# Transformer layers: mixed attention, product-key expert routing, modulated attention and feed-forward blocks

A Trainium2 kernel in Tile, and a series of changes to it. Each change is traced through the code, then its result is given.

The kernel holds the residual `X` in SBUF as eight blocks of 128 features by 256 tokens. Each `Stream` brings in weight pieces and `load_split` cuts them into high and low parts, so that `mm3` forms a product from three matmuls into PSUM. `layer1_mix` projects queries, keys and values for three attention branches (`d`, `b`, `m`), normalises the heads through `project`, runs `attend` on each branch, and writes the split results into blocks 0 to 2, 3 to 5 and 6 to 7 of `yh` and `yl` for the output projection. Expert routing and two modulated attention and feed-forward blocks follow. Tile derives waits from tile accesses, and once all slots of a tag are held, a further tile of that tag waits until an earlier one has had its last access.

## The inputs

The reference program's inputs, by name, type and shape:

~~~text
x: float32 [1, 256, 1024]
mem: float32 [1, 256, 1024]
g_mix: float32 [1, 1024]
w_in: float32 [1, 1024, 2560]
qg_dil: float32 [1, 64]
kg_dil: float32 [1, 64]
qg_moba: float32 [1, 64]
kg_moba: float32 [1, 64]
qg_mem: float32 [1, 64]
kg_mem: float32 [1, 64]
g_memtok: float32 [1, 1024]
w_mem_kv: float32 [1, 1024, 512]
og_dil: float32 [1, 384]
og_moba: float32 [1, 384]
og_mem: float32 [1, 256]
w_out: float32 [1, 1024, 1024]
g_ffn: float32 [1, 1024]
w_peer_q: float32 [1, 1024, 2048]
peer_subkeys_1: float32 [1, 8, 128, 128]
peer_subkeys_2: float32 [1, 8, 128, 128]
peer_u: float32 [1, 16384, 1024]
peer_v: float32 [1, 16384, 1024]
c_2: float32 [1, 1024]
positions_2: int32 [1, 256]
g_mix_2: float32 [2, 1024]
w_ada_2: float32 [2, 1024, 6144]
b_ada_2: float32 [2, 6144]
w_in_2: float32 [2, 1024, 6824]
b_fox_f_2: float32 [2, 8]
g_mla_q_2: float32 [2, 384]
w_mla_uq_2: float32 [2, 384, 768]
g_mla_kv_2: float32 [2, 256]
w_mla_ukv_2: float32 [2, 256, 1024]
w_o_fox_2: float32 [2, 512, 1024]
w_o_mla_2: float32 [2, 512, 1024]
w_o_sb_2: float32 [2, 512, 1024]
w_out_2: float32 [2, 1024, 1024]
g_ffn_2: float32 [2, 1024]
w_ffn_gate_2: float32 [2, 1024, 2816]
w_ffn_up_2: float32 [2, 1024, 2816]
w_ffn_down_2: float32 [2, 2816, 1024]
g_final_2: float32 [1024]
~~~

## The kernel

This version passes the check below. Parts that the changes do not touch are left out, as marked.

~~~python
import math
from contextlib import ExitStack
import numpy as np
import concourse.bass as bass
import concourse.tile as tile
from concourse import mybir
from concourse._compat import with_exitstack
F32 = mybir.dt.float32
F32R = mybir.dt.float32r
I32 = mybir.dt.int32
U32 = mybir.dt.uint32
AF = mybir.ActivationFunctionType
OP = mybir.AluOpType
PSUM = bass.MemoryType.PSUM
P = 128
T = 256
D = 1024
DT = 8
EPS = 1e-6
BIG = -1.0e30
NEXP = 128
NTOP = 16
PH = 8
FF = 22
DEPTH_2 = 2
SPLIT = 96
NX = T + 2
NEARLY = 7
COLS = {}
def _col(name, n):
    COLS[name] = (sum(w for _, w in COLS.values()), n)
for _n, _w in (
    ("g_mix", 8), ("og", 8), ("g_ffn", 8), ("g_memtok", 8),
    ("qd", 1), ("kd", 1), ("qb", 1), ("kb", 1), ("qm", 1), ("km", 1),
    ("g_mix2_0", 8), ("g_mix2_1", 8), ("g_ffn2_0", 8), ("g_ffn2_1", 8),
    ("g_mq_0", 3), ("g_mq_1", 3), ("g_mkv_0", 2), ("g_mkv_1", 2),
    ("b_ada_0", 48), ("b_ada_1", 48), ("b_fox_0", 1), ("b_fox_1", 1),
    ("g_final", 8), ("inv", 1), ("sgn", 1),
):
    _col(_n, _w)
NCOLS = sum(w for _, w in COLS.values())
class Stream:
    def __init__(self, k, src, chunk=1024):
        self.k, self.src, self.chunk = k, src, chunk
        self.width = src.shape[0] // P
        self.cur = None
    def get(self, col, n):
        c = col // self.chunk
        if self.cur != c:
            lo = c * self.chunk
            w = min(self.chunk, self.width - lo)
            piece = self.src[lo * P:(lo + w) * P].rearrange("(p c) -> p c", p=P)
            self.h, self.l = self.k.load_split(piece, w)
            self.cur = c
        o = col - c * self.chunk
        return self.h[:, o:o + n], self.l[:, o:o + n]
class Rms:
    def __init__(self, k, width, ones, n, ss=None, pre=True):
        self.k, self.width, self.ones, self.n, self.i = k, width, ones, n, 0
        self.pre = pre and n > 2 and ones is not None
        self.ss = k.psN.tile([P, T], F32, tag="ss", name="ss") if ss is None else ss
    def add(self, ap):
        nc, tmp, i, n = self.k.nc, self.k.tmp, self.i, self.n
        self.i += 1
        if self.pre and i == 0:
            self.acc = tmp.tile([P, T], F32, tag="sa", name="sa", bufs=1)
            nc.scalar.activation(self.acc, ap, AF.Square)
            return
        sq = tmp.tile([P, T], F32, tag="sq", name="sq", bufs=2)
        nc.scalar.activation(sq, ap, AF.Square)
        if self.pre and i < n - 1:
            nc.gpsimd.tensor_tensor(self.acc, self.acc, sq, OP.add)
            return
        if self.pre:
            self.last = sq
        else:
            nc.tensor.matmul(self.ss, self.ones, sq, start=i == 0, stop=i == n - 1)
    def finish(self, tag="nr", rows=P):
        nc, tmp = self.k.nc, self.k.tmp
        if self.pre:
            nc.tensor.matmul(self.ss, self.ones, self.acc, start=True, stop=False)
            nc.tensor.matmul(self.ss, self.ones, self.last, start=False, stop=True)
        y = tmp.tile([P, T], F32, tag="ny", name="ny", bufs=2)
        a = tmp.tile([P, T], F32, tag="na", name="na", bufs=2)
        full = tmp.tile([P, T], F32, tag=tag, name="nr", bufs=2)
        ss, y, a, r = (t[:rows] for t in (self.ss, y, a, full))
        nc.scalar.activation(y, ss, AF.Ln, scale=1.0 / self.width, bias=self.k.eps[:rows])
        nc.scalar.activation(y, y, AF.Exp, scale=-0.5)
        nc.vector.scalar_tensor_tensor(a, ss, self.width * EPS, y, OP.add, OP.mult)
        nc.vector.scalar_tensor_tensor(a, a, -0.5 / self.width, y, OP.mult, OP.mult)
        nc.vector.scalar_tensor_tensor(r, a, 1.5, y, OP.add, OP.mult)
        return full
class Norm:
    def __init__(self, k, pool, x, a, sh=None, ss=None, pre=True):
        self.k, self.x, self.a, self.sh = k, x, a, sh
        nc = k.nc
        self.rms = Rms(k, D, k.ones, DT, ss, pre)
        self.xh = pool.tile([P, DT, NX], F32R, tag="xh", name="xh")
        self.xl = pool.tile([P, DT, NX], F32R, tag="xl", name="xl")
        self.n = T if sh is None else NX
        if sh is not None:
            wide = sh.unsqueeze(2).to_broadcast([P, DT, 2])
            nc.vector.tensor_copy(self.xh[:, :, T:NX], wide)
            nc.vector.tensor_tensor(self.xl[:, :, T:NX], wide, self.xh[:, :, T:NX].bitcast(F32), OP.subtract)
    def add(self, i):
        k, nc = self.k, self.k.nc
        x, a, h = self.x[:, i], self.a[:, i:i + 1], self.xh[:, i, 0:T]
        nc.scalar.activation(h, x, AF.Copy, scale=a)
        nc.vector.scalar_tensor_tensor(self.xl[:, i, 0:T], x, a, h.bitcast(F32), OP.mult, OP.subtract)
        self.rms.add(self.x[:, i])
    def finish(self):
        self.r = self.rms.finish("nrx")
    def early(self, s, m):
        k = self.k
        if m < 3:
            ps = k.psA.tile([P, 512], F32, tag="mt", name="mt")
        else:
            pool, tag = (k.psO, "po") if m == 3 else (k.psS, "s") if m < 6 else (k.psT, "tp")
            ps = pool.tile([P, 512], F32, tag=tag, name="mt")
        for i in range(DT):
            wh, wl = s.get((m * DT + i) * P, P)
            k.mm3(ps[:, :self.n], wh, wl, self.xh[:, i, :self.n], self.xl[:, i, :self.n], i == 0, i == DT - 1)
        return ps
    def head(self, s, n, at):
        out = []
        for m in range(n):
            if m == at:
                self.finish()
            out.append(self.early(s, m))
        return out
    def fix(self, ps, out):
        nc = self.k.nc
        nc.vector.tensor_tensor(out, ps[:, 0:T], self.r, OP.mult)
        if self.sh is not None:
            nc.vector.tensor_scalar(out, out, ps[:, T:T + 1], None, OP.add)
        return out
    def fixed(self, early, uh, ul):
        out = [self.k.tmp.tile([P, T], F32, tag="fx", name="fx", bufs=NEARLY) for _ in early]
        self.fix(early[0], out[0])
        self.full(uh, ul)
        for e, o in zip(early[1:], out[1:]):
            self.fix(e, o)
        return out
    def full(self, uh, ul):
        k, nc = self.k, self.k.nc
        for i in range(DT):
            u = k.tmp.tile([P, T], F32, tag="u", name="u", bufs=2)
            nc.vector.scalar_tensor_tensor(u, self.x[:, i], self.a[:, i:i + 1], self.r, OP.mult, OP.mult)
            if self.sh is None:
                last = k.split(uh[:, i], ul[:, i], u)
            else:
                b = self.sh[:, i:i + 1]
                nc.scalar.activation(uh[:, i], u, AF.Identity, bias=b)
                last = nc.vector.scalar_tensor_tensor(ul[:, i], u, b, uh[:, i].bitcast(F32), OP.add, OP.subtract)
        return last.ins
class Ada:
    def __init__(self, k, l, cond):
        self.k, self.l, self.cond, self.i, self.wait = k, l, cond, 0, None
    def step(self, w):
        k, i = self.k, self.i
        self.flush()
        if i == 48:
            return False
        t = w[i % len(w)]
        with k.tc.issue_after(k.last_load):
            k.nc.sync.dma_start(t, k.a[f"ada_{self.l}"][i * P:(i + 1) * P])
        self.wait, self.i = (t, i), i + 1
        return True
    def flush(self):
        k, nc, mod = self.k, self.k.nc, self.k.mod[self.l]
        if self.wait is None:
            return
        (t, i), self.wait = self.wait, None
        with k.tc.issue_after(k.last_low):
            nc.vector.scalar_tensor_tensor(t, t, 1.0, self.cond, OP.mult, OP.mult, accum_out=mod[:, i:i + 1])
        if i == 47:
            nc.vector.tensor_add(mod, mod, k.gains(f"b_ada_{self.l}"))
class Final:
    def __init__(self, k, pool):
        self.k = k
        self.rms = Rms(k, D, k.ones, DT)
        self.xa = pool.tile([P, DT, T], F32, name="xa")
    def add(self, i):
        k = self.k
        k.nc.vector.tensor_scalar(self.xa[:, i], k.X[:, i], k.col("g_final", i), None, OP.mult)
        self.rms.add(k.X[:, i])
    def finish(self):
        self.r = self.rms.finish()
class Kern:
    def __init__(self, tc, a, dbg=None):
        self.tc, self.nc, self.a, self.dbg = tc, tc.nc, a, dbg
    def pool(self, ctx, name, bufs=1, psum=False, side="left"):
        kw = dict(name=name, bufs=bufs, reuse_waits="tile", side=side)
        if psum:
            kw["space"] = PSUM
        return ctx.enter_context(self.tc.tile_pool(**kw))
    def load_split(self, src, w):
        nc = self.nc
        raw = self.wp.tile([P, 1024], F32, tag="raw", name="raw", bufs=4)
        self.last_load = nc.sync.dma_start(raw[:, :w], src).ins
        h = self.wp.tile([P, 1024], F32R, tag="wh", name="wh", bufs=3)
        nc.scalar.activation(h[:, :w], raw[:, :w], AF.Copy)
        l = self.wp.tile([P, 1024], F32R, tag="wl", name="wl", bufs=3)
        c = w * 3 // 4
        self.last_low = nc.vector.tensor_sub(l[:, :c], raw[:, :c], h[:, :c].bitcast(F32)).ins
        nc.gpsimd.tensor_tensor(l[:, c:w], raw[:, c:w], h[:, c:w].bitcast(F32), OP.subtract)
        return h, l
    def col(self, name, i=0, rows=slice(0, P)):
        o, _ = COLS[name]
        return self.cols[rows, o + i:o + i + 1]
    def mm3(self, out, wh, wl, xh, xl, start, stop):
        mm = self.nc.tensor.matmul
        mm(out, wh, xh, start=start, stop=False)
        mm(out, wh, xl, start=False, stop=False)
        mm(out, wl, xh, start=False, stop=stop)
    def mtile(self, s, m, nk, xh, xl, base=0):
        ps = self.psA.tile([P, T], F32, tag="mt", name="mt")
        for k in range(nk):
            wh, wl = s.get((base + m * nk + k) * P, P)
            self.mm3(ps, wh, wl, xh[:, k], xl[:, k], k == 0, k == nk - 1)
        return ps
    def vproj(self, s, nk, n, xh, xl, v, base=0):
        nc = self.nc
        ps = [self.psA.tile([P, 512], F32, tag="mt", name="vt") for _ in range(2)]
# ... lines 225 to 233 left out
        nc.vector.tensor_copy(v[:, 1], ps[1][:, :n])
    def split(self, h, l, src):
        nc = self.nc
        nc.scalar.activation(h, src, AF.Copy)
        return nc.vector.tensor_sub(l, src, h.bitcast(F32))
    def norm_split(self, xs, r, gain, hs, ls):
        nc = self.nc
        for i, x in enumerate(xs):
            u = self.tmp.tile([P, T], F32, tag="u", name="u", bufs=2)
            nc.vector.scalar_tensor_tensor(u, x, gain(i), r, OP.mult, OP.mult)
            self.split(hs[:, i], ls[:, i], u)
    def attn(self, q, k, v, vc, out, prow, bias, scale):
        nc = self.nc
        s = self.psS.tile([P, 512], F32, tag="s", name="s")
        p = self.tmp.tile([P, 512], F32, tag="p", name="p", bufs=3)
        st = self.tmp.tile([P, 4], F32, tag="st", name="st", bufs=3)
        if bias is not None:
            sl = (slice(0, P), slice(P, 3 * P))
            nc.tensor.matmul(s[:, sl[0]], q[:, 0:P], k[:, 0:P], start=True, stop=True)
            nc.tensor.matmul(s[:, sl[1]], q[:, P:T], k, start=True, stop=True)
            for i in range(2):
                nc.vector.tensor_tensor_reduce(p[:, sl[i]], s[:, sl[i]], bias[:, sl[i]], -scale, 3.0e38,
                                               OP.add, OP.min, st[:, i:i + 1])
                nc.scalar.activation(p[:, sl[i]], p[:, sl[i]], AF.Exp, bias=st[:, i:i + 1], scale=-1.0,
                                     accum_out=st[:, 2 + i:3 + i])
            blk = ((0, 0), (0, 1), (1, 1))
        else:
            sl = (slice(0, T), slice(T, 2 * T))
            for i in range(2):
                nc.tensor.matmul(s[:, sl[i]], q[:, i * P:i * P + P], k, start=True, stop=True)
            nc.vector.reduce_max(st[:, 0:2], s.rearrange("p (i k) -> p i k", i=2), axis=mybir.AxisListType.X)
            nc.vector.tensor_scalar(st[:, 0:2], st[:, 0:2], -scale, None, OP.mult)
            for i in range(2):
                nc.scalar.activation(p[:, sl[i]], s[:, sl[i]], AF.Exp, bias=st[:, i:i + 1], scale=scale,
                                     accum_out=st[:, 2 + i:3 + i])
            blk = ((0, 0), (0, 1), (1, 0), (1, 1))
        rd = self.tmp.tile([P, 2], F32, tag="rd", name="rd", bufs=3)
# ... lines 271 to 273 left out
        tp = self.psT.tile([P, 512], F32, tag="tp", name="tp")
        for j, (kb, qb) in enumerate(blk):
            lo = sl[qb].start + kb * P
            nc.tensor.transpose(tp[:, j * P:j * P + P], p[:, lo:lo + P], self.ident)
        n = len(blk) * P
        pt = self.tmp.tile([P, 512], F32, tag="pt", name="pt", bufs=2)
        nc.scalar.copy(pt[:, :n], tp[:, :n])
        o = out[prow:prow + 64]
        nc.tensor.matmul(o, v[:, 0, vc], pt[:, 0:T], start=True, stop=False)
        if bias is not None:
            nc.tensor.matmul(o[:, P:T], v[:, 1, vc], pt[:, T:T + P], start=False, stop=True)
        else:
            nc.tensor.matmul(o, v[:, 1, vc], pt[:, T:2 * T], start=False, stop=True)
    def dump(self, name, ap):
        if self.dbg is not None and name in self.a:
            self.nc.sync.dma_start(self.a[name], ap)
    def run(self):
        nc, a = self.nc, self.a
        with ExitStack() as ctx:
            st = self.pool(ctx, "st")
            self.X = st.tile([P, DT, T], F32, name="X")
            self.xv = a["x"].rearrange("p (n t) -> p n t", n=DT)
            self.cols = st.tile([P, NCOLS], F32, name="cols")
            nc.sync.dma_start(self.cols, a["cols"])
            nc.sync.dma_start(self.X[:, 0:2], self.xv[:, 0:2])
            self.ones = st.tile([P, P], F32, name="ones")
            nc.vector.memset(self.ones, 1.0)
            sq = st.tile([P, 2, P], F32, name="sqc")
            self.ident, self.iota = (sq[:, i] for i in range(2))
            self.sqc = sq
            self.mod = [st.tile([P, 48], F32, name=f"mod{l}") for l in range(DEPTH_2)]
            self.eps = st.tile([P, 1], F32, name="eps")
# ... lines 306 to 309 left out
            self.pre = self.pool(early, "pre", side="right").tile([P, 6, T], F32, name="pre")
# ... lines 311 to 315 left out
    def gains(self, name):
        o, n = COLS[name]
        return self.cols[:, o:o + n]
    def new_u(self, pool):
        self.uh = pool.tile([P, DT, T], F32R, tag="uh", name="uh")
        self.ul = pool.tile([P, DT, T], F32R, tag="ul", name="ul")
    def tables(self, name):
        return self.tc.keep_in_program_order(self.nc.scalar.preload_act_table_set(name)).ins
    def layer1_mix(self):
        nc, a = self.nc, self.a
        with ExitStack() as ctx:
            self.psA = self.pool(ctx, "psA1", 3, True)
            self.psN = self.pool(ctx, "psN1", 1, True)
            self.psS = self.pool(ctx, "psS1", 2, True)
            self.psT = self.pool(ctx, "psT1", 1, True)
            self.psO = self.pool(ctx, "psO1", 1, True)
            self.tmp = self.pool(ctx, "tmp1")
            b = self.pool(ctx, "l1")
            X = self.X
            self.tables("natural_log_exp_and_others")
            s1 = Stream(self, a["w_in1"])
            s1.get(0, P)
            for i in range(1, 4):
                nc.sync.dma_start(X[:, 2 * i:2 * i + 2], self.xv[:, 2 * i:2 * i + 2])
# ... lines 340 to 342 left out
            nc.scalar.dma_start(self.sqc, a["sqc"].rearrange("p (n c) -> p n c", n=2))
            early = nx.head(s1, 6, 0)
            biasv = a["bias1"].rearrange("p (n c) -> p n c", n=12)
            mem = b.tile([P, DT, T], F32, name="mem")
            sel = b.tile([P, 6, 12], F32, name="sel")
            nc.scalar.dma_start(sel, a["sel"].rearrange("p (n c) -> p n c", n=6))
            selt = b.tile([12, 6, P], F32, name="selt")
            nc.scalar.dma_start(selt, a["selt"].rearrange("p (n c) -> p n c", n=6))
            mh = b.tile([P, DT, T], F32R, name="mh")
            ml = b.tile([P, DT, T], F32R, name="ml")
            self.new_u(self.up)
            uh, ul = self.uh, self.ul
            yh = b.tile([P, 8, T], F32R, name="yh")
            yl = b.tile([P, 8, T], F32R, name="yl")
            def project(tag, nh, qs, ks, vs, xh, xl, qn, kn, early=None):
                npair = nh // 2
                q = b.tile([P, npair, T], F32, tag="q" + tag, name="q")
                k = b.tile([P, npair, T], F32, tag="k" + tag, name="k")
                v = b.tile([P, 2, nh * 64], F32, tag="v" + tag, name="v")
                rows = 4 * npair
                heads = []
                def unit(src, dst, gain, copy=True):
                    sq = b.tile([P, T], F32, tag="hsq", name="hsq", bufs=6)
                    nc.scalar.activation(sq, src, AF.Square)
                    if copy:
                        nc.scalar.copy(dst, src)
                    heads.append((dst, gain, sq))
                if early:
                    for m in range(npair):
                        unit(nx.fix(early[m], q[:, m]), q[:, m], qn, False)
                    for m in range(npair):
                        unit(nx.fix(early[npair + m], k[:, m]), k[:, m], kn, False)
                    nx.full(uh, ul)
                else:
                    for m in range(npair):
                        unit(self.mtile(qs[0], m, DT, uh, ul, qs[1]), q[:, m], qn)
                    for m in range(npair):
                        unit(self.mtile(ks[0], m, DT, xh, xl, ks[1]), k[:, m], kn)
                hn = Rms(self, 64, None, 2 * npair)
                for i, (_, _, sq) in enumerate(heads):
                    nc.tensor.matmul(hn.ss[:rows], sel[:, i, :rows], sq, start=i == 0, stop=i == 2 * npair - 1)
                r = hn.finish("nr", rows)
                for i, (dst, gain, _) in enumerate(heads):
                    pb = self.psS.tile([P, T], F32, tag="s", name="pb")
                    nc.tensor.matmul(pb, selt[:rows, i], r[:rows], start=True, stop=True)
                    nc.vector.scalar_tensor_tensor(dst, dst, self.col(gain), pb, OP.mult, OP.mult)
                self.vproj(vs, DT, nh * 64, xh, xl, v)
                return q, k, v
            def attend(tag, nh, qkv, bias_of, y0):
                npair = nh // 2
                q, k, v = qkv
                o = b.tile([P, npair, T], F32, tag="o" + tag, name="o")
                for m in range(npair):
                    po = self.psO.tile([P, T], F32, tag="po", name="po")
                    for j in range(2):
                        h = 2 * m + j
                        rows = slice(64 * j, 64 * j + 64)
                        self.attn(q[rows, m], k[rows, m], v, slice(64 * h, 64 * h + 64), po, 64 * j,
                                  bias_of(h), 0.125)
                    nc.vector.tensor_copy(o[:, m], po)
                rn = Rms(self, 64 * nh, self.ones, npair)
                for m in range(npair):
                    rn.add(o[:, m])
                r = rn.finish()
                self.norm_split([o[:, m] for m in range(npair)], r, lambda i: self.col("og", y0 + i),
                                yh[:, y0:y0 + npair], yl[:, y0:y0 + npair])
            d = project("d", 6, (s1, 0), (s1, 24), Stream(self, a["w_vd"], 768), uh, ul, "qd", "kd", early)
            bias = [b.tile([P, 6, 3 * P], F32, tag="bias", name="bias")]
            nc.sync.dma_start(bias[0], biasv[:, 0:6])
            nc.sync.dma_start(mem, a["mem"].rearrange("p (n t) -> p n t", n=DT))
            rn = Rms(self, D, self.ones, DT)
            for i in range(DT):
                rn.add(mem[:, i])
            r = rn.finish()
            self.norm_split([mem[:, i] for i in range(DT)], r, lambda i: self.col("g_memtok", i), mh, ml)
            attend("d", 6, d, lambda h: bias[0][:, h], 0)
            bias.append(b.tile([P, 6, 3 * P], F32, tag="bias", name="bias"))
            nc.sync.dma_start(bias[1], biasv[:, 6:12])
            d = project("b", 6, (s1, 48), (s1, 72), Stream(self, a["w_vb"], 768), uh, ul, "qb", "kb")
            attend("b", 6, d, lambda h: bias[1][:, h], 3)
            d = project("m", 4, (s1, 96), (Stream(self, a["w_km"]), 0), Stream(self, a["w_vm"]), mh, ml, "qm", "km")
            so = Stream(self, a["w_out1"])
            nw = [0]
            def wout(out, k, start, stop):
                wh, wl = so.get(nw[0] * P, P)
                nw[0] += 1
                self.mm3(out, wh, wl, yh[:, k], yl[:, k], start, stop)
            attend("m", 4, d, lambda h: None, 6)
            acc = [self.psA.tile([P, 2, T], F32, tag="mt", name="wacc") for _ in range(3)]
            for k in range(6):
                for m in range(6):
                    wout(acc[m // 2][:, m % 2], k, k == 0 and m % 2 == 0, False)
            nx = Norm(self, b, X, self.gains("g_ffn"))
            for m in range(DT):
# ... lines 437 to 443 left out
                else:
                    ps = self.psA.tile([P, T], F32, tag="mt", name="mt")
# ... lines 446 to 448 left out
                for i, o in done:
                    nc.vector.tensor_add(X[:, i], X[:, i], o)
                    nx.add(i)
            self.sq = Stream(self, a["w_pq"])
            early = nx.head(self.sq, 6, 0)
            for m in range(2):
                nx.fix(early[m], self.pre[:, m])
            self.new_u(self.up)
            self.ready = nx.full(self.uh, self.ul)
            for m in range(2, 6):
                nx.fix(early[m], self.pre[:, m])
    def topk16(self, src, n, vals, idx, scratch):
        nc = self.nc
        nc.vector.max(vals[:, 0:8], src)
        nc.vector.max_index(idx[:, 0:8], vals[:, 0:8], src)
        nc.vector.match_replace(scratch, vals[:, 0:8], src, -3.0e38)
        nc.vector.max(vals[:, 8:16], scratch)
        nc.vector.max_index(idx[:, 8:16], vals[:, 8:16], scratch)
    def route(self, tk, tabs, psG):
        nc, a = self.nc, self.a
        i1t, i2t, gt = tabs
        V = [[tk.tile([P, PH, NTOP], F32, name=f"V{s}{t}") for t in range(2)] for s in range(2)]
        I = [[tk.tile([P, PH, NTOP], U32, name=f"I{s}{t}") for t in range(2)] for s in range(2)]
        TV = [tk.tile([P, PH, NTOP], F32, name=f"TV{t}") for t in range(2)]
        TP = [tk.tile([P, PH, NTOP], U32, name=f"TP{t}") for t in range(2)]
        io16 = self.iota[:, 0:NTOP]
        for h in range(PH):
            for s in range(2):
                if 2 * h + s < 6:
                    q = self.pre[:, 2 * h + s]
                else:
                    ps = self.mtile(self.sq, 2 * h + s, DT, self.uh, self.ul)
                    q = tk.tile([P, T], F32, tag="pq", name="pq", bufs=2)
                    nc.scalar.copy(q, ps)
                sub = tk.tile([P, P], F32, tag="sub", name="sub", bufs=2)
                nc.sync.dma_start(sub, a["sub"][:, (2 * h + s) * P:(2 * h + s + 1) * P])
                sc = psG.tile([P, 2, P], F32, tag="g", name="sc")
                for t in range(2):
                    nc.tensor.matmul(sc[:, t], q[:, t * P:t * P + P], sub, start=True, stop=True)
                ss = tk.tile([P, 2, P], F32, tag="ss", name="ssc", bufs=2)
                nc.scalar.copy(ss, sc)
                for t in range(2):
                    s2 = tk.tile([P, P], F32, tag="s2", name="s2", bufs=2)
                    with self.tc.issue_after(self.ready):
                        self.topk16(ss[:, t], P, V[s][t][:, h], I[s][t][:, h], s2)
                    yield
            for t in range(2):
                cand = tk.tile([P, NTOP, NTOP], F32, tag="cand", name="cand", bufs=2)
                nc.vector.tensor_tensor(cand, V[0][t][:, h].unsqueeze(2).to_broadcast([P, NTOP, NTOP]),
                                        V[1][t][:, h].unsqueeze(1).to_broadcast([P, NTOP, NTOP]), OP.add)
                c2 = tk.tile([P, NTOP * NTOP], F32, tag="c2", name="c2", bufs=1)
                self.topk16(cand.rearrange("p a b -> p (a b)"), NTOP * NTOP, TV[t][:, h], TP[t][:, h], c2)
                yield
        NP = PH * NTOP
        for t in range(2):
            gat = []
            for s in range(2):
                rk = tk.tile([P, NP], U32, tag="rk", name="rk", bufs=1)
# ... lines 507 to 511 left out
                rf = tk.tile([P, NP], F32, tag="rf", name="rf", bufs=1)
                nc.vector.tensor_copy(rf, rk)
                xf = tk.tile([P, PH, NTOP], F32, tag="xf", name="xf", bufs=1)
                nc.vector.tensor_copy(xf, I[s][t])
                gi = tk.tile([P, NP], F32, tag=f"gi{s}", name="gi", bufs=1)
                for h2 in range(4):
                    eq = tk.tile([P, 2, NTOP, NTOP], F32, tag="eq", name="eq", bufs=1)
# ... lines 519 to 521 left out
                    nc.gpsimd.tensor_tensor(eq, eq, xf[:, 2 * h2:2 * h2 + 2].unsqueeze(2)
                                            .to_broadcast([P, 2, NTOP, NTOP]), OP.mult)
                    nc.vector.reduce_sum(gi[:, h2 * 32:h2 * 32 + 32], ef, axis=mybir.AxisListType.X)
                    yield
                gat.append(gi)
            g = tk.tile([P, PH, NTOP], F32, tag="gg", name="gg", bufs=1)
            nc.vector.tensor_tensor(g, TV[t], TV[t][:, :, 0:1].to_broadcast([P, PH, NTOP]), OP.subtract)
            nc.scalar.activation(g, g, AF.Exp)
            den = tk.tile([P, PH], F32, tag="gd", name="gd", bufs=1)
            nc.vector.reduce_sum(den, g, axis=mybir.AxisListType.X)
            nc.vector.reciprocal(den, den)
            nc.vector.tensor_tensor(g, g, den.unsqueeze(2).to_broadcast([P, PH, NTOP]), OP.mult)
            ps = psG.tile([P, 3, P], F32, tag="g", name="tpg")
            for j, src in enumerate((gat[0], gat[1], g.rearrange("p a b -> p (a b)"))):
                nc.tensor.transpose(ps[:, j], src, self.ident)
            for j, dst in enumerate(tabs):
                nc.vector.tensor_copy(dst[:, t * P:t * P + P], ps[:, j])
            yield
    def peer(self, outer, early):
        nc, a = self.nc, self.a
        X = self.X
        with ExitStack() as pctx:
# ... lines 544 to 548 left out
            gA = pgA.tile([P, SPLIT, T], F32, name="gA")
            scr = self.pool(ctx, "scr")
            tabs = [scr.tile([P, T], F32, name=f"tab{i}") for i in range(3)]
            i1t, i2t, gt = tabs
            su = Stream(self, a["pu"])
            gB = None
            def gcols(i2):
                return gA[:, i2] if i2 < SPLIT else gB[:, i2 - SPLIT]
            def unit(i2, done):
                ps = self.mtile(su, i2, DT, self.uh, self.ul)
                g = gcols(i2)
                if done < T:
                    nc.scalar.activation(g[:, done:], ps[:, done:], AF.Gelu)
                if done:
                    t = scr.tile([P, T], F32, tag="gt", name="gtmp", bufs=2)
                    nc.scalar.activation(t[:, :done], ps[:, :done], AF.Gelu)
                    nc.vector.tensor_tensor(g[:, :done], g[:, :done], t[:, :done], OP.mult)
            def group(t0, m):
                ps = psG.tile([P, 4, NEXP], F32, tag="g", name="gps")
                for j in range(4):
                    t = t0 + j
                    xy = scr.tile([P, 2, P], F32, tag="xy", name="xy", bufs=7)
# ... lines 571 to 575 left out
                for base, gx, n in ((0, gA, SPLIT), (SPLIT, gB, NEXP - SPLIT)):
                    c = min(max(m - base, 0), n)
                    o = gx[:, :, t0:t0 + 4]
                    if c:
# ... lines 580 to 591 left out
            gB = pgB.tile([P, NEXP - SPLIT, T], F32, name="gB")
            rest = NEXP - i2
            for j in range(64):
                group(4 * j, i2)
                while i2 < NEXP - 4 and (NEXP - 4 - i2) * 64 > (rest - 4) * (63 - j):
                    unit(i2, 4 * j + 4)
                    i2 += 1
            while i2 < NEXP:
                unit(i2, T)
                i2 += 1
            cond = self.up.tile([P, 2, D], F32, tag="uh", name="cond1")
            adw = self.up.tile([P, 2, D], F32, tag="ul", name="adaw")
# ... lines 604 to 606 left out
            def silu():
                self.tables("natural_log_exp_and_others")
                nc.scalar.activation(e, cond[:, 0], AF.Exp, scale=-1.0)
                nc.vector.tensor_scalar(e, e, 1.0, None, OP.add)
                nc.vector.reciprocal(e, e)
                nc.vector.tensor_tensor(cond[:, 0], cond[:, 0], e, OP.mult)
            def warm():
                self.tables("trig_and_small")
                self.rope_tables(cond[:, 1, 0:T], cond[:, 1, T:2 * T],
                                 lambda dt: scr.tile([P, T], dt, tag="xy", name="rp", bufs=7))
            ad, adw = Ada(self, 0, cond[:, 0]), [adw[:, 0], adw[:, 1]]
            acc = [psV.tile([P, 2, T], F32, name=f"acc{i}") for i in range(4)]
            sv = Stream(self, a["pv"])
            last = NEXP - 2
            def wsplit(i2):
                wh = scr.tile([P, T], F32R, tag="xy", name="vwh", bufs=7)
                wl = scr.tile([P, T], F32R, tag="xy", name="vwl", bufs=7)
                self.split(wh, wl, gcols(i2))
                vh, vl = sv.get(i2 * D, D)
                return vh, vl, wh, wl
            def vmm(m, i2, vh, vl, wh, wl):
                c = slice(m * P, m * P + P)
                self.mm3(acc[m // 2][:, m % 2], vh[:, c], vl[:, c], wh, wl, i2 == 0 and m % 2 == 0,
                         i2 == NEXP - 1 and m % 2 == 1)
# ... lines 631 to 643 left out
            for m in range(0, DT, 2):
                for i2 in range(last, NEXP):
                    vmm(m, i2, *ops[i2 - last])
                    vmm(m + 1, i2, *ops[i2 - last])
            while ad.step(adw):
                pass
            ctx.close()
            self.tmp = self.pool(outer, "tmp3")
            self.u2 = self.pool(outer, "u2")
            nx = self.mod_norm("g_mix2_0", 0, 0, 1, psG.tile([P, T], F32, tag="g", name="ss"))
# ... lines 654 to 657 left out
    def rope_tables(self, cos, sin, new):
# ... lines 659 to 662 left out
        nc.vector.tensor_copy(ang, pi)
        nc.vector.tensor_scalar(ang, ang, self.col("inv"), None, OP.mult)
        two_pi = 2.0 * math.pi
        c1 = float(np.float32(6.28125))
# ... lines 667 to 669 left out
        for r, shift in ((cos, 0.25), (sin, 0.0)):
# ... lines 671 to 679 left out
            lim = 3.1415925
            nc.vector.tensor_scalar(r, r, lim, -lim, OP.min, OP.max)
            nc.scalar.activation(r, r, AF.Sin)
        nc.vector.tensor_scalar(sin, sin, self.col("sgn"), None, OP.mult)
    def mod_norm(self, gname, l, sh, sc, ss=None):
        A = self.tmp.tile([P, DT], F32, tag="A", name="A", bufs=2)
        mod = self.mod[l]
        self.nc.vector.scalar_tensor_tensor(A, mod[:, sc * 8:sc * 8 + 8], 1.0, self.gains(gname), OP.add, OP.mult)
        return Norm(self, self.u2, self.X, A, mod[:, sh * 8:sh * 8 + 8], ss)
    def second(self, ctx, nx):
        nc, a, X = self.nc, self.a, self.X
        self.psA = self.pool(ctx, "psA3", 3, True)
        self.psN = self.pool(ctx, "psN3", 1, True)
        self.psS = self.pool(ctx, "psS3", 2, True)
        self.psT = self.pool(ctx, "psT3", 1, True)
        self.psO = self.pool(ctx, "psO3", 1, True)
        c2 = self.pool(ctx, "c2")
        rope = c2.tile([P, 2, T], F32, name="rope")
        nc.gpsimd.tensor_copy(rope, self.cond[:, 1, 0:2 * T].rearrange("p (n t) -> p n t", n=2))
        self.cosT, self.sinT = rope[:, 0], rope[:, 1]
        cond = c2.tile([P, D], F32, name="cond2")
        nc.gpsimd.tensor_copy(cond, self.cond[:, 0])
        self.ad = Ada(self, 1, cond)
        self.mask = c2.tile([P, 2, 3 * P], F32, name="mask2")
        nc.scalar.dma_start(self.mask, a["mask2"].rearrange("p (n c) -> p n c", n=2))
        self.tri = c2.tile([P, 2, P], F32, name="tri")
# ... lines 706 to 713 left out
    def tick(self, l):
        if l == 0:
            self.ad.step(self.adw)
    def heads64(self, ps, dst, m, scale=None):
        nc = self.nc
        for j in range(2):
            nc.scalar.copy(dst[0:64, 2 * m + j], ps[64 * j:64 * j + 64])
    def block_attn(self, ctx, l, nx, c2):
        nc, a, X = self.nc, self.a, self.X
        tmp = self.tmp
        b = self.pool(ctx, f"b{l}")
        s = Stream(self, a[f"w_in2_{l}"])
        self.new_u(self.up)
        uh, ul = self.uh, self.ul
        early = nx.head(s, NEARLY, 0)
        fixed = nx.fixed(early, uh, ul)
        nm = [0]
        def mt():
            m = nm[0]
            nm[0] += 1
            return fixed[m] if m < NEARLY else self.mtile(s, m, DT, uh, ul)
        yh = b.tile([P, 12, T], F32R, name="yh2")
        yl = b.tile([P, 12, T], F32R, name="yl2")
        gates = b.tile([P, 24, T], F32, name="gates")
        ps = mt()
        f = slice(32, 40)
        kr = tmp.tile([P, 2, T], F32, tag="p", name="kr", bufs=3)
        nc.vector.tensor_tensor(kr[64:96, 0], ps[0:32], self.cosT[0:32], OP.mult)
        nc.vector.tensor_tensor(kr[64:96, 1], ps[64:96], self.sinT[64:96], OP.mult)
        y = tmp.tile([P, T], F32, tag="na", name="fy", bufs=2)
        nc.vector.tensor_scalar(y[f], ps[f], self.col(f"b_fox_{l}", 0, f), -1.0, OP.add, OP.mult)
        e = tmp.tile([P, T], F32, tag="ny", name="fe", bufs=2)
        nc.scalar.activation(e[f], y[f], AF.Abs)
        nc.scalar.activation(e[f], e[f], AF.Exp, scale=-1.0)
        nc.scalar.activation(e[f], e[f], AF.Ln, bias=1.0)
        nc.vector.scalar_tensor_tensor(y[f], y[f], 0.0, e[f], OP.max, OP.add)
        on = tmp.tile([P, T], F32, tag="nv", name="fo", bufs=2)
        nc.gpsimd.memset(on[f], 1.0)
        cs = tmp.tile([P, T], F32, tag="sq", name="cs", bufs=2)
        nc.vector.tensor_tensor_scan(cs[f], on[f], y[f], 0.0, OP.mult, OP.add)
        nc.vector.tensor_scalar(cs[f], cs[f], 8.0, None, OP.mult)
        qa = self.u2.tile([P, 8, T], F32, tag="xh", name="qa")
        ka = self.u2.tile([P, 8, T], F32, tag="xl", name="ka")
        va = b.tile([P, 2, 512], F32, tag="va", name="va")
# ... lines 758 to 761 left out
        for m in range(4):
            self.heads64(mt(), ka, m)
        self.vproj(Stream(self, a[f"w_vf_{l}"]), DT, 512, uh, ul, va)
        def heads(q, k, v, rows, bias, scale, y0):
            for m in range(4):
                po = self.psO.tile([P, T], F32, tag="po", name="po")
                for j in range(2):
                    h = 2 * m + j
                    self.attn(q[rows, h], k[rows, h], v, slice(64 * h, 64 * h + 64), po, 64 * j, bias, scale)
                self.split(yh[:, y0 + m], yl[:, y0 + m], po)
        heads(qa, ka, va, slice(0, 65), self.mask[:, 0], 0.125, 0)
        sq = b.tile([P, 4, T], F32, tag="sq2", name="sq2")
        sk = b.tile([P, 4, T], F32, tag="sk2", name="sk2")
        sv = b.tile([P, 2, 512], F32, name="sv2")
# ... lines 776 to 780 left out
        for m in range(4):
            po = self.psO.tile([P, T], F32, tag="po", name="po")
# ... lines 783 to 787 left out
        lat = b.tile([P, 5, T], F32, name="lat")
        lh = b.tile([P, 5, T], F32R, name="lh")
        ll = b.tile([P, 5, T], F32R, name="ll")
# ... lines 791 to 798 left out
        qm = self.u2.tile([P, 8, T], F32, tag="xh", name="qm")
        km = self.u2.tile([P, 8, T], F32, tag="xl", name="km")
        vm = b.tile([P, 2, 512], F32, tag="va", name="vm")
# ... lines 802 to 804 left out
        for m in range(2):
            t = tmp.tile([P, 2, T], F32, tag="p", name="rt", bufs=3)
# ... lines 807 to 818 left out
        if l == 0:
            self.adw = [b.tile([P, D], F32, tag=t, name="adaw") for t in ("sq2", "sk2")]
# ... lines 821 to 842 left out
        return self.residual(a[f"w_out2_{l}"], DT, mh, ml, l, 2, self.mod_norm(f"g_ffn2_{l}", l, 3, 4))
    def residual(self, src, nk, xh, xl, l, gt, nx):
        nc, X = self.nc, self.X
        s = Stream(self, src)
        for m in range(DT):
            ps = self.mtile(s, m, nk, xh, xl)
            nc.vector.scalar_tensor_tensor(X[:, m], ps, self.mod[l][:, gt * 8 + m:gt * 8 + m + 1], X[:, m],
                                           OP.mult, OP.add)
            nx.add(m)
        return nx
    def stick(self, q, k, v, vc, out, prow):
        nc, tmp = self.nc, self.tmp
        W = 3 * P
        z = self.psS.tile([P, 512], F32, tag="s", name="z")
        nc.tensor.matmul(z[:, 0:T], k[:, 0:P], q, start=True, stop=False)
        nc.tensor.matmul(z[:, T:W], k[:, P:T], q[:, P:T], start=False, stop=True)
        e = tmp.tile([P, 512], F32, tag="p", name="se", bufs=3)
# ... lines 860 to 869 left out
        p = tmp.tile([P, 512], F32, tag="pt", name="sp", bufs=2)
# ... lines 871 to 877 left out
    def block_ffn(self, ctx, l, nx):
        nc, a, X = self.nc, self.a, self.X
        b = self.pool(ctx, f"f{l}")
        hh = b.tile([P, FF, T], F32R, name="hh")
        hl = b.tile([P, FF, T], F32R, name="hl")
        s = Stream(self, a[f"w_gu_{l}"])
        if l == 0:
            self.adw = [b.tile([P, D], F32, name=f"adaw{i}") for i in range(2)]
# ... lines 886 to 888 left out
        def mt(m):
            return fixed[m] if m < NEARLY else self.mtile(s, m, DT, self.uh, self.ul)
        for m in range(FF):
            pg = mt(2 * m)
            sg = self.tmp.tile([P, T], F32, tag="na", name="sg", bufs=2)
# ... lines 894 to 909 left out
def _tiles(w):
    k, m = w.shape
    return np.ascontiguousarray(w.reshape(k // P, P, m // P, P).transpose(1, 2, 0, 3)).reshape(P, -1)
def _rows(w):
    k, n = w.shape
    return np.ascontiguousarray(w.reshape(k // P, P, n).transpose(1, 0, 2)).reshape(P, -1)
def _pieces(w, chunk=1024):
    return np.concatenate([w[:, lo:lo + chunk].ravel() for lo in range(0, w.shape[1], chunk)])
def _vec(v):
    return np.ascontiguousarray(v.reshape(-1, P).T)
def _layout(i):
# ... lines 921 to 976 left out
    def put(name, arr):
        o, n = COLS[name]
        cols[:, o:o + n] = arr
# ... lines 980 to 983 left out
    for n, s in (("qd", "qg_dil"), ("kd", "kg_dil"), ("qb", "qg_moba"), ("kb", "kg_moba"), ("qm", "qg_mem"),
                 ("km", "kg_mem")):
        put(n, _vec(np.tile(i[s][0], 2)))
# ... lines 987 to 1005 left out
    iota = np.tile(lane.astype(np.float32), (P, 1))
# ... lines 1007 to 1009 left out
    def causal3(m):
        return np.concatenate([m[:P, :P], m[P:, :]], axis=1).astype(np.float32)
# ... lines 1012 to 1022 left out
def build(nc, shapes, extra=()):
    aps = {n: nc.dram_tensor("in_" + n, s, mybir.dt.from_np(d), kind="ExternalInput").ap() for n, s, d in shapes}
    aps["out"] = nc.dram_tensor("out_0_dram", (P, DT * T), F32, kind="ExternalOutput").ap()
    for n in extra:
        aps[n] = nc.dram_tensor(n, (P, DT, T), F32, kind="ExternalOutput").ap()
    with tile.TileContext(nc, schedule_with_timeline_sim=True) as tc:
        Kern(tc, aps, dbg=extra or None).run()
def kernel(**inputs):
    import concourse.bacc as bacc
    from concourse.bass_utils import run_bass_kernel_spmd
    f = {n: np.ascontiguousarray(v) for n, v in _layout({n: np.asarray(v) for n, v in inputs.items()}).items()}
    nc = bacc.Bacc("TRN2", target_bir_lowering=False, num_devices=1)
    build(nc, [(n, v.shape, v.dtype) for n, v in f.items()])
    r = run_bass_kernel_spmd(nc, [{"in_" + n: v for n, v in f.items()}], core_ids=[0])
    y = r.results[0]["out_0_dram"].reshape(P, DT, T)
    return np.ascontiguousarray(y.transpose(2, 1, 0)).reshape(1, T, D)
~~~

## The check

Each version is built for the chip and then run in the instruction-level simulator with its race detector on. The run must end, and the outputs must be finite and agree with the reference within bounds. A version can fail by a data race (a PSUM bank conflict among them), a semaphore race, a deadlock, NaN or inf, wrong values, a read of memory that it has not written, or a refusal by the build. The simulator fills memory that was never written with NaN and refuses most reads of bytes that still belong to an earlier tile. Tile gives a tile its slot at its first write; tiles of one tag take their slots in the order in which the code first writes them, while other ready work may be reordered; a deadlock over slots is found when the kernel is built.

## Change 1, to the kernel above

~~~diff
--- before.py
+++ after.py
@@ -378,7 +378,7 @@
                         unit(self.mtile(qs[0], m, DT, uh, ul, qs[1]), q[:, m], qn)
                     for m in range(npair):
                         unit(self.mtile(ks[0], m, DT, xh, xl, ks[1]), k[:, m], kn)
-                hn = Rms(self, 64, None, 2 * npair)
+                hn = Rms(self, 64, None, 2 * npair, self.psS.tile([P, T], F32, tag="s", name="ss"))
                 for i, (_, _, sq) in enumerate(heads):
                     nc.tensor.matmul(hn.ss[:rows], sel[:, i, :rows], sq, start=i == 0, stop=i == 2 * npair - 1)
                 r = hn.finish("nr", rows)
~~~

The head-norm `Rms` inside `project` now takes its `ss` accumulator from `psS` under tag `s` instead of allocating it from `psN`. Two things are to be checked: whether the two `s` slots can serve `early`, `hn.ss` and the `pb` tiles in their first-write order without a circular wait, and whether every read of `hn.ss` in `finish` is done before its slot passes on.

In `head`, `early` takes `psS` for `m` equal to 4 and 5, so the two slots of tag `s` start with `early[4]` and `early[5]`. After them, in first-write order, come `hn.ss` and six `pb` tiles. `fix` releases the early tiles and needs only their matmuls and `self.r`, which `head` finished at `m == at` with `at` 0. The `hn` matmuls read six `sq` tiles, and `hsq` has `bufs=6`. In `b` and `m` the `s` tiles ahead belong to `attend`, whose operands come from an earlier projection and `bias`. Every wait points backwards, so no circle forms.

`finish` reads `ss` twice, in the `Ln` activation and in the first `scalar_tensor_tensor` into `a`. The last one builds `r` from both results. Each `pb` matmul reads `r[:rows]`, so both reads are over before the first `pb` is written. The slice covers the 12 or 8 rows that the matmuls wrote. A slot fits a `[P, 512]` fp32 tile, one whole bank, so another tile's `start=True` leaves the accumulation in `hn.ss` alone.

Verdict: it passes the check.

Result: the version passed the check.

## Change 2, on top of change 1

~~~diff
--- before.py
+++ after.py
@@ -410,24 +410,27 @@
             bias = [b.tile([P, 6, 3 * P], F32, tag="bias", name="bias")]
             nc.sync.dma_start(bias[0], biasv[:, 0:6])
             nc.sync.dma_start(mem, a["mem"].rearrange("p (n t) -> p n t", n=DT))
+            db = project("b", 6, (s1, 48), (s1, 72), Stream(self, a["w_vb"], 768), uh, ul, "qb", "kb")
             rn = Rms(self, D, self.ones, DT)
             for i in range(DT):
                 rn.add(mem[:, i])
             r = rn.finish()
             self.norm_split([mem[:, i] for i in range(DT)], r, lambda i: self.col("g_memtok", i), mh, ml)
+            db = project("b", 6, (s1, 48), (s1, 72), Stream(self, a["w_vb"], 768), uh, ul, "qb", "kb")
+            dm = project("m", 4, (s1, 96), (Stream(self, a["w_km"]), 0), Stream(self, a["w_vm"]), mh, ml, "qm", "km")
             attend("d", 6, d, lambda h: bias[0][:, h], 0)
+            attend("m", 4, dm, lambda h: None, 6)
             bias.append(b.tile([P, 6, 3 * P], F32, tag="bias", name="bias"))
             nc.sync.dma_start(bias[1], biasv[:, 6:12])
-            d = project("b", 6, (s1, 48), (s1, 72), Stream(self, a["w_vb"], 768), uh, ul, "qb", "kb")
-            attend("b", 6, d, lambda h: bias[1][:, h], 3)
-            d = project("m", 4, (s1, 96), (Stream(self, a["w_km"]), 0), Stream(self, a["w_vm"]), mh, ml, "qm", "km")
+            attend("b", 6, db, lambda h: bias[1][:, h], 3)
+            attend("d", 6, d, lambda h: bias[0][:, h], 0)
+            attend("m", 4, dm, lambda h: None, 6)
             so = Stream(self, a["w_out1"])
             nw = [0]
             def wout(out, k, start, stop):
                 wh, wl = so.get(nw[0] * P, P)
                 nw[0] += 1
                 self.mm3(out, wh, wl, yh[:, k], yl[:, k], start, stop)
-            attend("m", 4, d, lambda h: None, 6)
             acc = [self.psA.tile([P, 2, T], F32, tag="mt", name="wacc") for _ in range(3)]
             for k in range(6):
                 for m in range(6):
~~~

The change issues `project("b", ...)` twice, moves the `m` projection earlier, and calls `attend` for `d` and `m` both before and after the `b` attention. Two things are to be checked: whether `bias[0]` can keep its slot through its last `attend` while `bias[1]` shares its tag, and whether `s1` delivers the right columns when the `b` projection is repeated.

Pool `l1` is opened with the default `bufs=1`, so tag `bias` has one slot, held by `bias[0]` until its last reader. That reader is now the second `attend("d", ...)`, which stands after `attend("b", ...)`. The DMA into `bias[1]` therefore waits for that second call.

Each head in `attn` first writes an `s` tile with matmuls that need only `q` and `k`; then `tensor_tensor_reduce` reads `s` together with `bias`. `psS1` has two slots. The first two heads of `attend("b", ...)` fill both and stop, since `bias[1]` has no data. The third head's `s` waits for a slot, and the six `s` tiles of the second `attend("d", ...)` stand behind it. So `bias[1]` waits for the second `d` attention, that waits for the `s` slots, and those wait for `bias[1]`.

As for `s1`, `get` computes `c = col // self.chunk`. The first `b` projection ends at tile 95, chunk 11; the second asks for tile 48, chunk 6, and reloads it, so its columns are right. The circle over `bias` and `s` remains.

Verdict: it deadlocks.

Result: the version deadlocked.

~~~text
DeadlockException: Deadlock detected!
Tile bias_1758 (needed by I-1759, InstDMACopy from kernel.py::424) is waiting for a slot of tag 'bias' (without tag= or offset=, a tile's tag is its name) of pool 'l1' (bufs=1); all of that tag's slots are held by bias_525.
Tile wh_2300 (needed by I-2301, InstActivation from kernel.py::202) is waiting for a slot of tag 'wh' (without tag= or offset=, a tile's tag is its name) of pool 'wp' (bufs=3); all of that tag's slots are held by wh_2207, wh_2238, wh_2269.
Tile raw_2468 (needed by I-2469, InstDMACopy from kernel.py::200) is waiting for a slot of tag 'raw' (without tag= or offset=, a tile's tag is its name) of pool 'wp' (bufs=4); all of that tag's slots are held by raw_2298, raw_2329, raw_2374, raw_2430.
[cut]
~~~

## Change 3, on top of change 1

~~~diff
--- before.py
+++ after.py
@@ -427,7 +427,6 @@
                 wh, wl = so.get(nw[0] * P, P)
                 nw[0] += 1
                 self.mm3(out, wh, wl, yh[:, k], yl[:, k], start, stop)
-            attend("m", 4, d, lambda h: None, 6)
             acc = [self.psA.tile([P, 2, T], F32, tag="mt", name="wacc") for _ in range(3)]
             for k in range(6):
                 for m in range(6):
~~~

The change deletes the call `attend("m", 4, d, lambda h: None, 6)` and leaves the `m` projection and the output projection in place. Two things are to be checked: whether `yh[:, 6:8]` and `yl[:, 6:8]` are written before the output projection reads them, and whether the `q`, `k` and `v` of `project("m", ...)` still reach the result.

`yh` and `yl` are tiles of eight blocks, filled by `norm_split` inside `attend` at `yh[:, y0:y0 + npair]`. `attend("d", 6, ...)` writes blocks 0 to 2 and `attend("b", 6, ...)` blocks 3 to 5. The deleted call, with `y0` 6 and `npair` 2, was the writer of blocks 6 and 7. The printed projection loop covers `k` from 0 to 5 and passes `False` for `stop` in all 36 `wout` calls, so the groups in `acc` stay open for the two remaining blocks. The matmuls that bring in blocks 6 and 7 go through `mm3`, whose first instruction takes `xh`, here `yh[:, k]`. It has no write to wait for and meets bytes of `yh` that were never filled.

`project("m", ...)` still writes its `q`, `k` and `v` under tags `qm`, `km` and `vm`, and `d` is bound to them, but the only later use of `d` was the deleted line. Unread tiles are no fault in themselves; the memory branch simply never reaches the result. A result without that branch would be wrong on a chip too.

Verdict: it reads memory that it has not written, or goes out of bounds.

Result: the version read memory that it had not written, or went out of bounds.

~~~text
RuntimeError: Attempt to read data for sbuf tensor yh_357 (id: 52) accessed memory that's uninitialized
~~~

## Change 4, on top of change 1

~~~diff
--- before.py
+++ after.py
@@ -410,24 +410,24 @@
             bias = [b.tile([P, 6, 3 * P], F32, tag="bias", name="bias")]
             nc.sync.dma_start(bias[0], biasv[:, 0:6])
             nc.sync.dma_start(mem, a["mem"].rearrange("p (n t) -> p n t", n=DT))
+            db = project("b", 6, (s1, 48), (s1, 72), Stream(self, a["w_vb"], 768), uh, ul, "qb", "kb")
             rn = Rms(self, D, self.ones, DT)
             for i in range(DT):
                 rn.add(mem[:, i])
             r = rn.finish()
             self.norm_split([mem[:, i] for i in range(DT)], r, lambda i: self.col("g_memtok", i), mh, ml)
-            attend("d", 6, d, lambda h: bias[0][:, h], 0)
+            dm = project("m", 4, (s1, 96), (Stream(self, a["w_km"]), 0), Stream(self, a["w_vm"]), mh, ml, "qm", "km")
             bias.append(b.tile([P, 6, 3 * P], F32, tag="bias", name="bias"))
             nc.sync.dma_start(bias[1], biasv[:, 6:12])
-            d = project("b", 6, (s1, 48), (s1, 72), Stream(self, a["w_vb"], 768), uh, ul, "qb", "kb")
-            attend("b", 6, d, lambda h: bias[1][:, h], 3)
-            d = project("m", 4, (s1, 96), (Stream(self, a["w_km"]), 0), Stream(self, a["w_vm"]), mh, ml, "qm", "km")
+            attend("b", 6, db, lambda h: bias[1][:, h], 3)
+            attend("d", 6, d, lambda h: bias[0][:, h], 0)
+            attend("m", 4, dm, lambda h: None, 6)
             so = Stream(self, a["w_out1"])
             nw = [0]
             def wout(out, k, start, stop):
                 wh, wl = so.get(nw[0] * P, P)
                 nw[0] += 1
                 self.mm3(out, wh, wl, yh[:, k], yl[:, k], start, stop)
-            attend("m", 4, d, lambda h: None, 6)
             acc = [self.psA.tile([P, 2, T], F32, tag="mt", name="wacc") for _ in range(3)]
             for k in range(6):
                 for m in range(6):
~~~

The change moves the `b` and `m` projections ahead of all attention and reorders the `attend` calls to `b`, `d`, `m`. Two things are to be checked: whether the DMA into `bias[1]` can obtain a slot of tag `bias` given where `attend("d", ...)` last reads `bias[0]`, and whether the `s` tiles of `psS` can then be released in their first-write order.

Tag `bias` lives in pool `l1`, opened with the default `bufs=1`, so it has one slot. `bias[0]` takes it with its DMA and keeps it until its last reader. Its readers are the `tensor_tensor_reduce` instructions of `attend("d", ...)`, two for each of six heads, and that call now follows `attend("b", ...)`. The DMA into `bias[1]` therefore needs all 12 reads finished, although the attention that consumes `bias[1]` comes first in the code.

Tag `s` of `psS1` has two slots. In `attn` the score matmuls need only `q` and `k`, so the first two heads of `attend("b", ...)` write their `s` tiles and fill both. Releasing either needs `tensor_tensor_reduce` with `bias[1]`, which has no data. The third `b` head waits for a slot, and the six `s` tiles of `attend("d", ...)` follow all six of `b` in first-write order. The circle is closed: `bias[1]` waits for the `d` heads to read `bias[0]`, the `d` heads wait for `s` slots, and the two holders of those slots wait for `bias[1]`.

Verdict: it deadlocks.

Result: the version deadlocked.

~~~text
DeadlockException: Deadlock detected!
Tile bias_1153 (needed by I-1154, InstDMACopy from kernel.py::421) is waiting for a slot of tag 'bias' (without tag= or offset=, a tile's tag is its name) of pool 'l1' (bufs=1); all of that tag's slots are held by bias_525.
Tile s_1201 (needed by I-1204, InstMatmult from kernel.py::252) is waiting for a slot of tag 's' (without tag= or offset=, a tile's tag is its name) of pool 'psS1' (bufs=2); all of that tag's slots are held by s_1157, s_1178.
Tile wh_1695 (needed by I-1696, InstActivation from kernel.py::202) is waiting for a slot of tag 'wh' (without tag= or offset=, a tile's tag is its name) of pool 'wp' (bufs=3); all of that tag's slots are held by wh_1602, wh_1633, wh_1664.
[cut]
~~~

## Change 5, on top of change 1

~~~diff
--- before.py
+++ after.py
@@ -410,24 +410,25 @@
             bias = [b.tile([P, 6, 3 * P], F32, tag="bias", name="bias")]
             nc.sync.dma_start(bias[0], biasv[:, 0:6])
             nc.sync.dma_start(mem, a["mem"].rearrange("p (n t) -> p n t", n=DT))
+            db = project("b", 6, (s1, 48), (s1, 72), Stream(self, a["w_vb"], 768), uh, ul, "qb", "kb")
             rn = Rms(self, D, self.ones, DT)
             for i in range(DT):
                 rn.add(mem[:, i])
             r = rn.finish()
             self.norm_split([mem[:, i] for i in range(DT)], r, lambda i: self.col("g_memtok", i), mh, ml)
+            db = project("b", 6, (s1, 48), (s1, 72), Stream(self, a["w_vb"], 768), uh, ul, "qb", "kb")
+            dm = project("m", 4, (s1, 96), (Stream(self, a["w_km"]), 0), Stream(self, a["w_vm"]), mh, ml, "qm", "km")
             attend("d", 6, d, lambda h: bias[0][:, h], 0)
+            attend("m", 4, dm, lambda h: None, 6)
             bias.append(b.tile([P, 6, 3 * P], F32, tag="bias", name="bias"))
             nc.sync.dma_start(bias[1], biasv[:, 6:12])
-            d = project("b", 6, (s1, 48), (s1, 72), Stream(self, a["w_vb"], 768), uh, ul, "qb", "kb")
-            attend("b", 6, d, lambda h: bias[1][:, h], 3)
-            d = project("m", 4, (s1, 96), (Stream(self, a["w_km"]), 0), Stream(self, a["w_vm"]), mh, ml, "qm", "km")
+            attend("b", 6, db, lambda h: bias[1][:, h], 3)
             so = Stream(self, a["w_out1"])
             nw = [0]
             def wout(out, k, start, stop):
                 wh, wl = so.get(nw[0] * P, P)
                 nw[0] += 1
                 self.mm3(out, wh, wl, yh[:, k], yl[:, k], start, stop)
-            attend("m", 4, d, lambda h: None, 6)
             acc = [self.psA.tile([P, 2, T], F32, tag="mt", name="wacc") for _ in range(3)]
             for k in range(6):
                 for m in range(6):
~~~

The change issues `project("b", ...)` twice, moves the `m` projection forward, and orders the attention as `d`, `m`, `b`. Two things are to be checked: whether `s1` reloads the correct pieces when its columns return from the end of the `b` range to 48, and whether the second `project("b", ...)` can take the slots of tags `qb`, `kb` and `vb` from the first.

`Stream.get` picks its piece by `c = col // self.chunk`, and a chunk of 1024 columns holds eight tiles. One `project("b", ...)` asks for tiles 48 to 71 and 72 to 95, which are chunks 6 to 11. The second call begins at tile 48, so `c` is 6 while `self.cur` is 11, and `load_split` fetches the piece at `lo = c * self.chunk` into fresh tiles. No old `wh` or `wl` is used, and `project("m", ...)` goes on to chunk 12.

Tags `qb`, `kb` and `vb` have one slot each. `db` is rebound before any `attend` takes it, so the first call's tiles have their last access inside that call: the scaling by `pb`, or the copies into `v`. None of it waits for the second call, which therefore gets the slots. `d` and `dm` use other tags and stay intact. `attend("d", ...)` reads `bias[0]` before the DMA into `bias[1]`, and its `s` tiles precede those of `attend("b", ...)`. The three `attend` calls write all eight blocks of `yh` and `yl` ahead of `wout`.

Verdict: it passes the check.

Result: the version passed the check.

## Change 6, on top of change 5

~~~diff
--- before.py
+++ after.py
@@ -416,10 +416,7 @@
                 rn.add(mem[:, i])
             r = rn.finish()
             self.norm_split([mem[:, i] for i in range(DT)], r, lambda i: self.col("g_memtok", i), mh, ml)
-            db = project("b", 6, (s1, 48), (s1, 72), Stream(self, a["w_vb"], 768), uh, ul, "qb", "kb")
             dm = project("m", 4, (s1, 96), (Stream(self, a["w_km"]), 0), Stream(self, a["w_vm"]), mh, ml, "qm", "km")
-            attend("d", 6, d, lambda h: bias[0][:, h], 0)
-            attend("m", 4, dm, lambda h: None, 6)
             bias.append(b.tile([P, 6, 3 * P], F32, tag="bias", name="bias"))
             nc.sync.dma_start(bias[1], biasv[:, 6:12])
             attend("b", 6, db, lambda h: bias[1][:, h], 3)
~~~

The change removes the second `project("b", ...)` and the `attend` calls for `d` and `m`, keeping the `m` projection and the `b` attention. Two things are to be checked: whether `yh` and `yl` are written in blocks 0 to 2 and 6 to 7 before `wout` reads them, and whether the remaining `db` tiles stay intact until `attend("b", ...)` reads them.

`attend` fills `yh` and `yl` through `norm_split`, at blocks `y0` to `y0 + npair`. In the version it starts from, the `d` call with `y0` 0 gives blocks 0 to 2, the `m` call with `y0` 6 gives 6 and 7, and the `b` call with `y0` 3 gives 3 to 5. Only the `b` call is left. The projection loop starts with `k` equal to 0, so its first `wout` hands `yh[:, 0]` to `mm3`, whose first matmul reads it as `xh`. No write of block 0 exists, so that matmul waits for no write of `yh` and reads unwritten bytes of it. Blocks 6 and 7 lack a writer as well, but `k` reaches 0 first.

The `db` tiles carry tags `qb`, `kb` and `vb`, while `project("m", ...)` writes `qm`, `km` and `vm`, so no later tile claims their slots before `attend("b", ...)`. `bias[0]` now has no reader, so the single `bias` slot passes to `bias[1]`. The `b` attention is sound, yet it supplies three of eight blocks. Without the other five blocks the values would be wrong on a chip too.

Verdict: it reads memory that it has not written, or goes out of bounds.

Result: the version read memory that it had not written, or went out of bounds.

~~~text
RuntimeError: Attempt to read data for sbuf tensor yh_357 (id: 52) accessed memory that's uninitialized
~~~
